# A change to a kernel

A Trainium2 kernel in raw Bass. Each change is traced through the code before it is run; then its result is given, and at the end why.

## The inputs

From the reference program:

~~~python
D_MODEL = 1024
BATCH = 1
SEQ = 512
DEPTH = 1
DEC_BATCH = 8
DEC_SEQ = 8
PAST_LEN = 1024
PAGE_SIZE = 128
HEAD_DIM = 64
MIX_WIDTH = D_MODEL
GROUP_WIDTH = MIX_WIDTH // 4
N_GROUP_HEADS = GROUP_WIDTH // HEAD_DIM
H_RWKV = N_GROUP_HEADS
H_FOX = N_GROUP_HEADS
H_MOBA = N_GROUP_HEADS
H_SB = N_GROUP_HEADS
H_ATT = H_FOX + H_MOBA + H_SB
RWKV_DECAY_RANK = 64
RWKV_A_RANK = 64
RWKV_GATE_RANK = 128
N_RWKV_COLS = 3 * GROUP_WIDTH + RWKV_DECAY_RANK + RWKV_A_RANK + RWKV_GATE_RANK
N_IN = N_RWKV_COLS + 3 * H_ATT * HEAD_DIM + H_FOX
D_FF = 4 * D_MODEL
MOBA_BLOCK = 256
MOBA_TOPK = 3
Q_BLOCK = 128
MOBA_Q_BLOCK = 64
RMS_EPS = 1e-6
RWKV_GN_EPS = 64e-5
RWKV_DECAY_OFFSET = 0.5
FORGET_BIAS = 3.0
POOL_NUM = 5
POOL_DEN = 4
kernel_name = 'hybrid_rwkv7_fox_moba_stickbreaking_step'
~~~

The reference program's inputs, by name, type and shape:

~~~text
x_prompt: float32 [1, 512, 1024]
x_sample: float32 [8, 8, 1024]
cache_kv: float32 [1, 80, 128, 2, 12, 64]
cache_logf: float32 [1, 80, 128, 4]
state_wkv: float32 [1, 8, 4, 64, 64]
state_shift: float32 [1, 8, 1024]
page_table: int32 [8, 8]
attn_norm: float32 [1, 1024]
w_in: float32 [1, 1024, 3332]
rwkv_mu: float32 [1, 1024]
rwkv_w0: float32 [1, 256]
rwkv_w_up: float32 [1, 64, 256]
rwkv_a0: float32 [1, 256]
rwkv_a_up: float32 [1, 64, 256]
rwkv_g_up: float32 [1, 128, 256]
rwkv_k_k: float32 [1, 256]
rwkv_k_a: float32 [1, 256]
rwkv_r_k: float32 [1, 4, 64]
rwkv_gn_w: float32 [1, 256]
rwkv_gn_b: float32 [1, 256]
q_norm: float32 [1, 8, 64]
k_norm: float32 [1, 8, 64]
b_forget: float32 [1, 4]
w_out: float32 [1, 1024, 1024]
mlp_norm: float32 [1, 1024]
w_mlp_up: float32 [1, 1024, 4096]
w_mlp_down: float32 [1, 4096, 1024]
~~~

## The kernel

This version passes the check below. Parts that the changes do not touch are left out, as marked.

~~~python
from contextlib import ExitStack
import numpy as np
import concourse.bass as bass
from concourse import mybir
F32 = mybir.dt.float32
I32 = mybir.dt.int32
F32R = mybir.dt.float32r
ALU = mybir.AluOpType
ACT = mybir.ActivationFunctionType
AX = mybir.AxisListType
D = 1024
SEQ, DB, DT = 512, 8, 8
NS = DB * DT
T = SEQ + NS
PAST, PAGE = 1024, 128
NPG = PAST // PAGE
HD = 64
H_ATT = 12
AW = H_ATT * HD
# ... lines 20 to 26 left out
SP_MAX = 30.0
# ... lines 28 to 30 left out
KEYS = PAST + NS
# ... lines 32 to 37 left out
K_ID, K_ONE, K_CAU, K_STR, K_ID64 = 0, 128, 256, 384, 512
N_CST = 576
R_SU, R_IU, R_LEV, R_L1, R_L1T, R_BM = 0, 576, 1152, 1472, 1536, 1600
N_RC = 2112
# ... lines 42 to 48 stand in the diff
    cst = np.zeros((128, N_CST), np.float32)
    cst[:, K_ID:K_ID + 128] = np.eye(128)
    cst[:, K_ONE:K_ONE + 128] = (p[:, None] // 64 == p[None, :] // 64)
    cst[:, K_CAU:K_CAU + 128] = np.where(p[None, :] <= p[:, None], 0, NEG)
    cst[:, K_STR:K_STR + 128] = np.where(p[None, :] < p[:, None], 0, NEG)
# ... lines 54 to 58 left out
    for at, keep in ((R_SU, q[:, None] < t[None, :]), (R_IU, q[:, None] <= t[None, :])):
# ... lines 60 to 72 left out
    for g in range(2):
        for strict in range(2):
            seen = (t[None, :] % DT < r[:, None]) if strict else (t[None, :] % DT <= r[:, None])
            ok = (t[None, :] // DT == 4 * g + owner[:, None]) & seen
            c0 = S_MASK + (2 * g + strict) * 64
# ... lines 78 to 87 left out
def build(nc, d, o):
    ctx = ExitStack()
    with ctx:
        def sb(name, shape, dt=F32):
            return ctx.enter_context(nc.sbuf_tensor(name, shape, dt))
        def sem(name):
            return ctx.enter_context(nc.semaphore(name))
        cst = sb("cst", [128, N_CST])
        rc = sb("rc", [128, N_RC])
        prm = sb("prm", [128, N_PRM])
        NW = 3
        VQ = sb("VQ", [128, 7680])
# ... lines 100 to 102 left out
        with ExitStack() as before:
            W, HM, QK, AR = (before.enter_context(nc.sbuf_tensor(n, shape, F32)) for n, shape in (
# ... lines 105 to 116 left out
        PS = ctx.enter_context(nc.psum_tensor("PS", [128, 8 * 512], F32))
        ident = cst[:, K_ID:K_ID + 128]
        ones_head = cst[:, K_ONE:K_ONE + 128]
        hT = HM
        mixT = HM
        qT, kT = QK[:, 0:6, :], QK[:, 6:12, :]
        xin = VQ[:, 0:5 * D].rearrange("p (t c) -> p t c", t=5)
        V = VQ[:, 0:5 * AW].rearrange("p (t c) -> p t c", t=5)
# ... lines 125 to 153 left out
        nmax = small[:, 192:200]
        rsum = small[:, 200:208]
        rinv = small[:, 208:216]
# ... lines 157 to 162 left out
        onec = small[:, 226:227]
        lfx = small[0:NS, 228:260]
        X4 = VQ[:, 5 * AW:]
        S0 = X4[:, 0:1024].rearrange("p (a b i) -> p a b i", a=2, b=DB)
        hexp = X4[:, 1024:2048].rearrange("p (a b i) -> p a b i", a=2, b=DB)
        uexp = AR[:, 7, 0:1024].rearrange("p (a b i) -> p a b i", a=2, b=DB)
# ... lines 169 to 181 stand in the diff
            ap = Wf[:, w0:w0 + n]
# ... lines 183 to 201 stand in the diff
        at3 = at2 + 3 * KEYS
        KTr = [KTw[:, c, :] for c in range(3)] + [ARf[:, at3:at3 + 512]]
        PTr = [ARf[:, a:a + 3 * 128] for a in (at3 + 512, at1 + KEYS, at1 + KEYS + 3 * 128)]
        assert at1 + KEYS + 6 * 128 <= 7 * 2 * T and at3 + 512 + 3 * 128 <= 16 * 2 * T
        Ys = X4[:, 2048 - AW:2048]
# ... lines 207 to 264 left out
        rw_done = sem("rw_done")
# ... lines 266 to 271 left out
        cb_ready = sem("cb_ready")
        s_ps = sem("s_ps")
        s_ev = sem("s_ev")
# ... lines 275 to 287 stand in the diff
        qbd_ready = sem("qbd_ready")
        call_ready = sem("call_ready")
        zh_ev = sem("zh_ev")
# ... lines 291 to 300 left out
        spv_ps = sem("spv_ps")
# ... lines 302 to 319 left out
        w_lo = sem("w_lo")
        y_ps = sem("y_ps")
        y_ready = sem("y_ready")
# ... lines 323 to 330 stand in the diff
        w_dn = d["w_mlp_down"][0].rearrange("(k p) c -> p k c", p=128)
        QC = 384
        QW = [QC] * 5 + [QC + 4]
        pieces = [w_in[:, :, g * 512:(g + 1) * 512] for g in range(2)]
        G_ORDER = [0, 1, 4, 2, 3, 5]
        G_AT = [G_ORDER.index(g) for g in range(6)]
# ... lines 337 to 359 left out
        def w_wait(eng, n):
            eng.wait_ge(in_w[n % NW], 16 * (n // NW + 1))
# ... lines 362 to 377 left out
        def page_at(eng, n):
            return bass.ds(eng.value_load(pt_sb[0:1, n:n + 1], min_val=0, max_val=d["cache_kv"].shape[1] - 1), 1)
# ... lines 380 to 382 left out
        for lev in range(5):
            STEPS += [(f"{k}{lev}", a) for k in (("W", "dX", "dXT") if lev < 4 else ("W", "dXT")) for a in (0, 1)]
        STEPS += [(k, a) for k in ("T1", "HT", "H", "G", "MT", "N") for a in (0, 1)]
# ... lines 386 to 404 stand in the diff
                out += less[i * len(less) // len(items):(i + 1) * len(less) // len(items)]
            return out
        ORDER = []
        for n in range(A_FROM):
            ORDER.append(("R", n))
            if n in (1, 5, 9):
                ORDER.append(("L", (n - 1) // 4))
        ORDER += beside([("R", n) for n in range(A_FROM, len(STEPS))], 0, A_BESIDE)
        ORDER += [("B", 0), ("G", 0)]
# ... lines 414 to 420 stand in the diff
            stage.append(("K", NU_K + u))
# ... lines 422 to 432 stand in the diff
            return s, g, p, x
        block = ctx.enter_context(nc.Block())
        @block.sync
        def _(sp):
            for i, (t0, nr) in enumerate(TILES):
                sp.dma_start(xin[0:nr, i, :], xrows(i)).then_inc(in_x[i], 16)
            sp.dma_start(cst[:, :], d["cst"]).then_inc(in_const, 16)
# ... lines 440 to 443 left out
            def load_w(n):
                if n >= NW:
                    sp.wait_ge(*used(n - NW))
                sp.dma_start(wview(n), pieces[n]).then_inc(in_w[n % NW], 16)
# ... lines 448 to 457 left out
            sp.dma_start(knorm, d["k_norm"].rearrange("l h d -> l (h d)").to_broadcast([128, 512])).then_inc(in_kn, 16)
# ... lines 459 to 461 left out
            sp.dma_start(Wf[:, prompt_c:prompt_c + N_PC], d["pcst"]).then_inc(in_pc, 16)
            sp.wait_ge(tr_ps, 20)
            sp.wait_ge(k_out, 16 * 10)
            sp.dma_start(X4[:, 0:1024], d["s0"]).then_inc(in_s0, 16)
            sp.wait_ge(in_const, 16 * 4)
            for n in range(DB * NPG):
# ... lines 468 to 488 stand in the diff
            for q in range(2):
                load_mlp(q)
            sp.wait_ge(stored, 16 * 12)
# ... lines 492 to 503 left out
        def _(pool):
# ... lines 505 to 507 left out
            for g in (2, 3):
                pool.wait_ge(qk_normed, 5 * (g + 1))
                for i, (t0, nr) in enumerate(TILES):
                    c0 = (g - 2) * QC
                    pool.dma_start(orows("kv", i, c0, c0 + QC), ring[0:nr, g % 2, i, :]).then_inc(k_out, 16)
            pool.wait_ge(qkv_ev, 30)
            for i, (t0, nr) in enumerate(TILES):
                pool.dma_start(orows("kv", i, AW, 2 * AW), V[0:nr, i, :]).then_inc(stored, 16)
            pool.wait_ge(logf_ready, 1)
            for i, (t0, nr) in enumerate(TILES):
                pool.dma_start(orows("logf", i, 0, 4), logf[0:nr, 4 * i:4 * i + 4]).then_inc(stored, 16)
            pool.wait_ge(rw_done, 1)
            pool.dma_start(o["wkv_prompt"], X4[:, 3648:3776]).then_inc(stored, 16)
# ... lines 521 to 532 stand in the diff
            pe.wait_ge(in_const, 16 * 4)
            for i, (t0, nr) in enumerate(TILES):
# ... lines 535 to 537 left out
                base = (i % 2) * 1024
# ... lines 539 to 563 left out
            def turn_qk(g):
                for t, (t0, nr) in enumerate(TILES):
# ... lines 566 to 569 left out
                    base = (6 + r % 2) * 512
# ... lines 571 to 574 left out
            def head_sums(j0, slot_n):
                for a in range(2):
# ... lines 577 to 579 left out
                    src = slot(slot_n)[:, a, :]
# ... lines 581 to 592 left out
            for j in range(6):
                if j >= 2:
                    pe.wait_ge(lora_ev, j - 1)
                rows = (slice(0, 64), slice(64, 128), slice(0, 128))[j // 2]
# ... lines 597 to 632 left out
            def rwkv_products():
# ... lines 634 to 663 left out
                for a in range(2):
                    base = begin("N", a, "G")
# ... lines 666 to 682 left out
                for a in range(2):
                    base = begin("U", a)
# ... lines 685 to 692 left out
                for a in range(2):
                    base = begin("Y", a, "U")
                    for c in range(NCH):
# ... lines 696 to 698 left out
                        if c == 8:
                            for h in (slice(0, 64), slice(64, 128)):
                                for b in range(DB):
                                    c0 = SEQ + b * DT
# ... lines 703 to 708 left out
                for a in range(2):
                    base = begin("SS", a)
# ... lines 711 to 723 left out
            def log_sums(n):
                if n == 1:
# ... lines 726 to 730 left out
                    mm(PS[0:32, 2560:2560 + NS], lfx, ident[0:NS, 0:NS], start=True, stop=True).then_inc(lt_ps, 1)
                if n == 2:
                    pe.wait_ge(cT_ready, 1)
                    pe.wait_ge(lfn_ready, 1)
                    pe.wait_ge(in_pc, 16)
                    for h in range(4):
# ... lines 737 to 790 stand in the diff
            def forget(g, k0, n):
                mm(z_part(0, n), rc[0:32, S_HB + 128 * g:S_HB + 128 * (g + 1)], Call[:, k0:k0 + n], start=True, stop=False)
# ... lines 793 to 807 left out
            def score_new(g):
                for x in range(3):
                    if x == 0:
                        pe.wait_ge(zh_ev, NPG * (g + 1))
# ... lines 812 to 817 left out
            def turn_probs(g, j):
                n = NJ * g + j
                nk = min(128, KEYS - j * 128)
# ... lines 821 to 824 left out
                for x in range(3):
                    last = turn(PS[0:nk, 3 * 512 + x * 128:3 * 512 + (x + 1) * 128], Z[g][x][:, j * 128:j * 128 + nk], ident)
                last.then_inc(spt_ps, 1)
            def times_values(g, j):
                n = NJ * g + j
                nk = min(128, KEYS - j * 128)
# ... lines 831 to 837 stand in the diff
                    else:
                        pe.wait_ge(cb_ready, 4)
# ... lines 840 to 846 stand in the diff
                last.then_inc(spv_ps, 1)
            def turn_result(g):
                pe.wait_ge(ys_ready, 3 * g + 3)
                for i in range(6):
                    last = turn(PS[:, 6 * 512 + i * 128:6 * 512 + (i + 1) * 128], Ys[:, i * 128:(i + 1) * 128], ident)
                last.then_inc(yt_ps, 1)
            rwkv = rwkv_products()
            for what, i in ORDER:
                if what == "R":
# ... lines 856 to 873 stand in the diff
                    pe.wait_ge(qbd_ready, 1)
                    pe.wait_ge(call_ready, 1)
                elif what == "K":
# ... lines 877 to 879 left out
                elif what == "N":
                    score_keys(NU_K * (i + 1) - 1)
                    score_new(i)
                elif what == "V":
                    g, j = divmod(i, NJ + 1)
                    if j < NJ:
                        turn_probs(g, j)
                    if j:
# ... lines 888 to 894 stand in the diff
                w_wait(pe, P_OUT + g)
                for t, (t0, nr) in enumerate(TILES):
# ... lines 897 to 899 left out
                    for k in range(KT):
                        last = mm(PS[0:nr, (n % 8) * 512:(n % 8 + 1) * 512], mixT[:, k, t0:t0 + nr],
# ... lines 902 to 904 left out
            for i, (t0, nr) in enumerate(TILES):
# ... lines 906 to 908 left out
                base = (i % 2) * 1024
# ... lines 910 to 964 left out
        def _(act):
            steps = [0]
            def link(ins):
                steps[0] += 1
                ins.then_inc(a_step, 1)
                act.wait_ge(a_step, steps[0])
# ... lines 971 to 980 left out
            def take(g):
                for t, (t0, nr) in enumerate(TILES):
# ... lines 983 to 985 left out
                    src = PS[0:nr, (n % 4) * 512:(n % 4) * 512 + QC]
# ... lines 987 to 993 left out
                    f(ring[0:nr, g % 2, t, :], src, ACT.Copy).then_inc(qkv_ev, 1)
# ... lines 995 to 998 left out
                    f(sqtmp[0:nr, r % 3, 0:nh * HD], ring[0:nr, g % 2, t, 0:nh * HD], ACT.Square).then_inc(sq_ready, 1)
            def deviations(g):
                act.wait_ge(sq_used, 5 * (g + 1))
                f(qrs, qss, ACT.Sqrt, scale=1.0 / HD, bias=eps).then_inc(qstd_ready, 1)
# ... lines 1003 to 1008 left out
            for j in range(6):
                act.wait_ge(lora_ps, j + 1)
                dst = halves(slot((8, 9, 10)[j // 2])[:, j % 2, :])
                if j < 4:
                    c = (C_W0, C_A0)[j // 2] + j % 2
                    f(dst, pair(2 + j % 2), ACT.Sigmoid, bias=prm[:, c:c + 1]).then_inc(lora_ev, 1)
                else:
                    f(dst, pair(2 + j % 2), ACT.Copy).then_inc(lora_ev, 1)
# ... lines 1017 to 1023 left out
            for dst, src, sign in ((1, 1, 1.0), (2, 0, 1.0), (3, 0, -1.0), (7, 7, 1.0)):
                f(slot(dst), slot(src), ACT.Exp, scale=sign).then_inc(exp_out, 1)
            take(3)
            deviations(3)
            take(5)
            act.wait_ge(logf_in, 1)
# ... lines 1030 to 1065 stand in the diff
                    if m >= 4:
                        act.wait_ge(kt_used, m - 3)
                    f(KTr[m % 4], PS[:, (m % 2) * 512:(m % 2 + 1) * 512], ACT.Copy).then_inc(kt_ev, 1)
            def softplus(g):
                act.wait_ge(z_low, g + 1)
                link(f(T1, T1, ACT.Exp))
                f(T1, T1, ACT.Ln, bias=1.0).then_inc(z_ln, 1)
            def soft_exp(g, x):
                act.wait_ge(z_max, 2 * g + x + 1)
                f(Z[g][x], Z[g][x], ACT.Exp, bias=zmax[:, 3 * g + x:3 * g + x + 1],
                  accum_out=zsum[:, 2 * g + x:2 * g + x + 1]).then_inc(z_exp, 1)
            def stick_exp(g):
                act.wait_ge(z_sb, g + 1)
                f(Z[g][2], Z[g][2], ACT.Exp, bias=zmax[:, 3 * g + 2:3 * g + 3]).then_inc(z_exp, 1)
            def take_result(g):
                act.wait_ge(spv_ps, NJ * (g + 1))
                act.wait_ge(zr_ready, g + 1)
                for x in range(3):
                    src = PS[:, 6 * 512 + x * 256:6 * 512 + (x + 1) * 256]
                    scale = zinv[:, 2 * g + x:2 * g + x + 1] if x < 2 else 1.0
                    f(Ys[:, x * 256:(x + 1) * 256], src, ACT.Copy, scale=scale).then_inc(ys_ready, 1)
            def place_result(g):
                act.wait_ge(yt_ps, g + 1)
                c0 = SEQ + g * NG_B * DT
                src = PS[:, 6 * 512:6 * 512 + 6 * 128].rearrange("p (x k b h q) -> p x k b h q", x=3, k=2, b=NG_B, h=4)
                for k in range(2):
                    for hf in range(2):
                        rows = slice(64 * hf, 64 * hf + 64)
# ... lines 1094 to 1106 stand in the diff
                        f(cb[:, h, :], PS[:, (4 + h) * 512:(5 + h) * 512], ACT.Copy).then_inc(cb_ready, 1)
                elif (what, i) == ("G", 0):
                    act.wait_ge(c_ev, len(STEPS))
                    f(slot(3), slot(3), ACT.Sqrt, bias=gneps).then_inc(gnstd_ready, 1)
                    nc.scalar.preload_act_table_set("natural_log_exp_and_others")
                elif what == "K":
# ... lines 1113 to 1124 left out
            def split_hi(q):
# ... lines 1126 to 1130 left out
                f(WH[:, q % 2, :], Wraw[:, q % 2, :], ACT.Copy).then_inc(w_hi, 1)
# ... lines 1132 to 1134 left out
            for i, (t0, nr) in enumerate(TILES):
                act.wait_ge(o_ev, 6 + i)
                f(xs[0:nr, i, :], x2[0:nr, i, :], ACT.Square, accum_out=ssq[0:nr, i:i + 1]).then_inc(x2_ssq, 1)
                act.wait_ge(x2_ssq, i + 1)
                f(rstd[:, i:i + 1], ssq[:, i:i + 1], ACT.Sqrt, scale=1.0 / D, bias=eps).then_inc(x2_std, 1)
            for i, (t0, nr) in enumerate(TILES):
                act.wait_ge(h2_f, i + 1)
                f(h2H[:, :, t0:t0 + nr], h2f[:, i % 2, :, 0:nr], ACT.Copy).then_inc(h2_hi, 1)
# ... lines 1143 to 1160 left out
        def _(dve):
            steps = [0]
            def link(ins):
                steps[0] += 1
                ins.then_inc(v_step, 1)
                dve.wait_ge(v_step, steps[0])
            tt, ts, stt = nc.vector.tensor_tensor, nc.vector.tensor_scalar, nc.vector.scalar_tensor_tensor
            copy, red, recip = nc.vector.tensor_copy, nc.vector.tensor_reduce, nc.vector.reciprocal
            MUL, ADD, SUB, MAX, MIN = ALU.mult, ALU.add, ALU.subtract, ALU.max, ALU.min
# ... lines 1170 to 1341 left out
            def rwkv_steps():
# ... lines 1343 to 1386 left out
                for a in range(2):
# ... lines 1388 to 1391 left out
                    src = take("MT", a)
# ... lines 1393 to 1403 left out
                for c in range(1, 8):
                    n = AT[f"seq{c}", 0]
                    dve.wait_ge(c_ps, n + 1)
                    src = PS[:, (n % 2) * 1024:(n % 2) * 1024 + 128].rearrange("p (a i) -> p a i", a=2)
                    dst = chunked(5)[:, :, c + 1, :] if c < 7 else sfin
                    tt(dst, src, chunked(3)[:, :, c, :], ADD).then_inc(c_ev, 1)
                    yield
                for a in range(2):
                    src = take("U", a)
# ... lines 1413 to 1415 left out
                for a in range(2):
                    copy(slot(6)[:, a, :], take("Y", a)).then_inc(c_ev, 1)
# ... lines 1418 to 1424 left out
                for a in range(2):
                    link(tt(S0[:, a], S0[:, a], pc[:, a, 8:16].unsqueeze(2).to_broadcast([128, DB, 64]), MUL))
                    src = take("SS", a)
                    tt(S0[:, a], S0[:, a], src[:, 0:512].rearrange("p (b i) -> p b i", b=DB), ADD).then_inc(c_ev, 1)
# ... lines 1429 to 1435 left out
                for a in range(2):
                    dve.wait_ge(c_ps, AT["GV", a] + 1)
                    ts(halves(slot(3)[:, a, :]), pair(AT["GV", a] % 2), 1.0 / HD, None, MUL).then_inc(c_ev, 1)
                    yield
            def rwkv_end():
# ... lines 1441 to 1446 left out
                for a in range(2):
                    link(ts(slot(6)[:, a, :], slot(6)[:, a, :], col(C_GW + a), col(C_GB + a), MUL, ADD))
                yield
                link(tt(slot(6), slot(6), slot(13), ADD))
# ... lines 1451 to 1500 stand in the diff
                    for hf in range(2):
                        rows = slice(64 * hf, 64 * hf + 64)
                        q0 = 16 * k + 8 * hf
                        ins = copy(qbd[rows, k:6:2, :, q0:q0 + 8],
                                   qT[rows, k:6:2, SEQ:T].rearrange("p j (b q) -> p j b q", b=DB))
                        if (k, hf) != (1, 1):
                            link(ins)
                ins.then_inc(qbd_ready, 1)
                dve.wait_ge(in_lf, 16 * DB * NPG)
                dve.wait_ge(in_sc, 16)
                nc.vector.tensor_tensor_scan(Call, onec[0:32].to_broadcast([32, KEYS]), Call, 0.0, MUL, ADD).then_inc(call_ready, 1)
            def take_scores(s):
# ... lines 1513 to 1516 left out
                for x in range(3):
                    ins = copy(Z[g][x][:, p * PAGE:(p + 1) * PAGE], PS[:, 2 * 512 + x * 128:2 * 512 + (x + 1) * 128])
                    if x < 2:
                        link(ins)
                ins.then_inc(zh_ev, 1)
            def take_new(g):
                dve.wait_ge(zn_ps, g + 1)
                for x in range(3):
                    c0 = S_MASK + (2 * g + (x == 2)) * 64
                    ins = tt(Z[g][x][:, PAST:KEYS], PS[:, 2 * 512 + x * 128:2 * 512 + x * 128 + NS], rc[:, c0:c0 + NS], ADD)
                    if x < 2:
                        link(ins)
                ins.then_inc(zn_ev, 1)
            def top_scores(g):
                zf, zm, zs = Z[g]
                dve.wait_ge(zh_ev, NPG * (g + 1))
# ... lines 1533 to 1536 left out
                red(zmax[:, 3 * g:3 * g + 1], zf, AX.X, MAX, negate=True).then_inc(z_max, 1)
            def choose_blocks(g):
# ... lines 1539 to 1547 left out
                red(zmax[:, 3 * g + 1:3 * g + 2], zm, AX.X, MAX, negate=True).then_inc(z_max, 1)
            def stick_scores(g):
# ... lines 1550 to 1555 left out
                ts(zmax[:, 3 * g + 2:3 * g + 3], T1[:, KEYS - 1:KEYS], -1.0, None, MUL).then_inc(z_sb, 1)
            def invert_sums(g):
                dve.wait_ge(z_exp, 3 * g + 2)
                recip(zinv[:, 2 * g:2 * g + 2], zsum[:, 2 * g:2 * g + 2]).then_inc(zr_ready, 1)
            def take_turned_p(g, j):
                n = NJ * g + j
                nk = min(128, KEYS - j * 128)
                dve.wait_ge(spt_ps, n + 1)
                if n >= 3:
                    dve.wait_ge(spv_ps, n - 2)
                copy(PTr[n % 3][0:nk, :], PS[0:nk, 3 * 512:3 * 512 + 3 * 128]).then_inc(spt_ev, 1)
            rwkv, norm = rwkv_steps(), rwkv_end()
            for what, i in ORDER:
                if what == "R":
                    next(rwkv)
                elif what == "L":
# ... lines 1572 to 1584 stand in the diff
                    if i % NU_K and i % 3 == 0:
                        take_scores(i // 3 - 1)
                elif what == "N":
                    take_scores(NPG * (i + 1) - 1)
                    take_new(i)
                elif what == "S":
# ... lines 1591 to 1602 left out
            for n in range(10):
# ... lines 1604 to 1607 left out
                tt(x, x, PS[0:nr, (n % 8) * 512:(n % 8 + 1) * 512], ADD).then_inc(o_ev, 1)
# ... lines 1609 to 1617 left out
            def take_h2(i):
                t0, nr = TILES[i]
                base = (i % 2) * 1024
# ... lines 1621 to 1653 left out
def kernel(**inputs):
# ... lines 1655 to 1657 left out
    cst, rc, sc, pcst = constants()
# ... lines 1659 to 1672 left out
    arrays.update(cst=cst, rc=rc, sc=sc, pcst=pcst, prm=prm)
# ... lines 1674 to 1691 left out
~~~

## The check

Each version is built for the chip and then run in the instruction-level simulator with its race detector on. The run must end, and the outputs must be finite and agree with the reference within bounds. A version can fail by a data race, a semaphore race, a deadlock, NaN or inf, wrong values, a read of memory that it has not written, or a refusal by the build. The simulator fills memory that was never written with NaN and refuses most reads of bytes that still belong to an earlier tile.

## Change 1, to the kernel above

~~~diff
--- before.py
+++ after.py
@@ -42,7 +42,7 @@
 S_MASK, S_HB, S_IOTA, S_QBD = 0, 256, 512, 516
 N_SC = S_QBD
 NG_B = 4
-A_FROM, A_BESIDE = 46, 14
+A_FROM, A_BESIDE = 12, 9
 N_PC = 512 + 64
 def constants():
     p = np.arange(128)
@@ -169,13 +169,12 @@
         sfin = X4[:, 3648:3776].rearrange("p (a i) -> p a i", a=2)
         def pages(at):
             return ARf[:, at:at + NG_B * AW].rearrange("p (r c) -> p r c", r=NG_B)
-        Kr = [pages(0), pages(7 * 2 * T)]
-        Vr = [pages(NG_B * AW), pages(7 * 2 * T + NG_B * AW)]
+        ring4 = [pages(at) for at in (0, 7 * 2 * T, NG_B * AW, 7 * 2 * T + NG_B * AW)]
         at1, at2 = 2 * NG_B * AW, 7 * 2 * T + 2 * NG_B * AW
         Call = X4[0:32, 2048:2048 + KEYS]
         cT = X4[0:4, 3136:3136 + SEQ]
         qbd = rc[:, S_QBD:S_QBD + 6 * DB * 32].rearrange("p (j b q) -> p j b q", j=6, b=DB)
-        NP_ = 5
+        NP_ = 3
         w0 = 0
         def wpart(n, shape_str=None, **kw):
             nonlocal w0
@@ -183,19 +182,18 @@
             w0 += n
             return ap.rearrange(shape_str, **kw) if shape_str else ap
         cb = wpart(4 * SEQ, "p (h k) -> p h k", h=4)
-        P4 = wpart(4 * 512, "p (r k) -> p r k", r=4)
-        Pp = [P4[:, r, :] for r in range(4)] + [X4[:, 3136:3648]]
+        T1p = wpart(2 * 512, "p (h k) -> p h k", h=2)
+        PTp = wpart(2 * 512, "p (h k) -> p h k", h=2)
         KTw = wpart(3 * 512, "p (r k) -> p r k", r=3)
         Zw = wpart(2 * KEYS, "p (r k) -> p r k", r=2)
         w0 = 4096 + 3 * 2 * T
         prompt_c = w0
         hot = wpart(512)
         own = wpart(NS)
+        w0 = 2 * 4096
+        Pp = wpart(NP_ * 2 * 512, "p (r h k) -> p r h k", r=NP_, h=2)
         T2p = wpart(520)
-        PTp = wpart(2 * 512, "p (r k) -> p r k", r=2)
-        Ya = wpart(2 * AW, "p (r k) -> p r k", r=2)
-        T1p = wpart(2 * 512, "p (r k) -> p r k", r=2)
-        assert w0 <= NW * 4096 and 4096 + 3 * 512 + 2 * KEYS <= prompt_c + N_PC
+        assert w0 <= NW * 4096 and 4096 + 3 * 512 + 2 * KEYS <= 2 * 4096
         Z = [[ARf[:, at2:at2 + KEYS], ARf[:, at2 + KEYS:at2 + 2 * KEYS], ARf[:, at1:at1 + KEYS]],
              [Zw[:, 0, :], Zw[:, 1, :], X4[:, 0:KEYS]]]
         T1 = ARf[:, at2 + 2 * KEYS:at2 + 3 * KEYS]
@@ -275,13 +273,13 @@
         a_in = sem("a_in")
         a_mid = sem("a_mid")
         sb_in = sem("sb_in")
-        p_out = sem("p_out")
+        p_exp = sem("p_exp")
+        p_norm = sem("p_norm")
+        p_stick = sem("p_stick")
         pt_ps = sem("pt_ps")
         pt_ev = sem("pt_ev")
         pv_ps = sem("pv_ps")
         pv_ev = sem("pv_ev")
-        mt_ps = sem("mt_ps")
-        mt_ev = sem("mt_ev")
         kt_ps = sem("kt_ps")
         kt_ev = sem("kt_ev")
         kt_used = sem("kt_used")
@@ -323,8 +321,8 @@
         in_x = [sem(f"in_x{i}") for i in range(5)]
         in_w = [sem(f"in_w{i}") for i in range(NW)]
         in_raw = [sem(f"in_raw{i}") for i in range(2)]
-        in_k = [sem(f"in_k{i}") for i in range(2)]
-        in_v = [sem(f"in_v{i}") for i in range(2)]
+        in_k = [sem(f"in_k{i}") for i in range(4)]
+        in_v = [sem(f"in_v{i}") for i in range(4)]
         w_in = d["w_in"][0].rearrange("(k p) c -> p k c", p=128)
         w_out = d["w_out"][0].rearrange("(k p) c -> p k c", p=128)
         w_up = d["w_mlp_up"][0].rearrange("(k p) c -> p k c", p=128)
@@ -386,19 +384,16 @@
         STEPS += [(f"seq{c}", 0) for c in range(1, 8)]
         STEPS += [(k, a) for k in ("U", "Y", "SS", "GM", "GV") for a in (0, 1)]
         AT = {s: n for n, s in enumerate(STEPS)}
-        UNITS = [(qt, h) for qt in range(4) for h in range(H_ATT)]
+        UNITS = [(qt, j) for qt in range(4) for j in range(H_ATT // 2)]
         NU = len(UNITS)
         def is_sb(u):
-            return 0 <= u < NU and UNITS[u][1] >= 8
-        NA, NG = NU + 8, 6
+            return 0 <= u < NU and UNITS[u][1] >= 4
+        NA, NG = NU + 2, 6
         NB_G = DB // NG_B
         NU_K = NPG * 3
         NJ = NPG + 1
-        def parts(i):
-            turned = i >= 18 and (i - 18) % 12 < 2
-            return [("A", i)] + [("Y", 2 * ((i - 18) // 12) + (i - 18) % 12)] * turned + [("a", i)]
         def beside(items, first, n):
-            less = [part for i in range(first, first + n) for part in parts(i)]
+            less = [(part, i) for i in range(first, first + n) for part in ("As", "Ap", "Ay")]
             out = []
             for i, item in enumerate(items):
                 out.append(item)
@@ -414,7 +409,7 @@
         stage = [("K", u) for u in range(NU_K)]
         for n in range(NG):
             stage.insert(n + (n + 1) // 2, ("G", n + 1))
-        ORDER += beside(stage + [("N", 0), ("S", 0)], A_BESIDE, 16)
+        ORDER += beside(stage + [("N", 0), ("S", 0)], A_BESIDE, 7)
         stage = []
         chain = [("P", 0), ("M", 0), ("X", 0), ("Q", 0), ("X", 1), ("X", 2)]
         for u in range(NU_K):
@@ -422,11 +417,33 @@
             stage += chain[u:u + 1]
             if u >= NU_K // 2 and u % 3 != 0:
                 stage.append(("V", 2 * (u // 3 - NPG // 2) + u % 3 - 1))
-        ORDER += beside(stage, A_BESIDE + 16, 18)
+        ORDER += beside(stage, A_BESIDE + 7, 7)
         stage = [("N", 1), ("V", NPG), ("S", 1), ("P", 1), ("V", NJ), ("M", 1), ("F", 0), ("X", 3), ("Q", 1), ("T", 0),
                  ("X", 4), ("X", 5)]
-        ORDER += beside(stage, A_BESIDE + 34, NA - A_BESIDE - 34)
+        ORDER += beside(stage, A_BESIDE + 14, NA - A_BESIDE - 14)
         ORDER += [("V", NJ + 1 + j) for j in range(NJ + 1)] + [("F", 1), ("T", 1)]
+        PAGES = [(ORDER.index(("K", 3 * s)), "K", s) for s in range(NB_G * NPG)]
+        PAGES += [(ORDER.index(("V", g * (NJ + 1) + p + 1)), "V", g * NPG + p) for g in range(NB_G) for p in range(NPG)]
+        PAGES = [(kind, s) for at, kind, s in sorted(PAGES)]
+        def page_home(kind, s):
+            return ring4[PAGES.index((kind, s)) % 4]
+        def page_wait(eng, kind, s):
+            n = PAGES.index((kind, s))
+            landed = in_k if kind == "K" else in_v
+            eng.wait_ge(landed[n % 4], 64 * sum(k == kind for k, x in PAGES[n % 4:n + 1:4]))
+        def load_pages(eng, kind, s):
+            n = PAGES.index((kind, s))
+            g, p = divmod(s, NPG)
+            landed = in_k if kind == "K" else in_v
+            if n >= 4:
+                was, before = PAGES[n - 4]
+                if was == "K":
+                    eng.wait_ge(kt_ps, 6 * (before + 1))
+                else:
+                    eng.wait_ge(spv_ps, NJ * (before // NPG) + before % NPG + 1)
+            for bb in range(NG_B):
+                src = d["cache_kv"][0, page_at(eng, (NG_B * g + bb) * NPG + p), :, int(kind == "V"), :, :]
+                eng.dma_start(ring4[n % 4][:, bb, :], src.rearrange("n t h c -> (n t) (h c)")).then_inc(landed[n % 4], 16)
         def unit_of(u):
             s, x = divmod(u, 3)
             g, p = divmod(s, NPG)
@@ -468,21 +485,16 @@
                 b, p = divmod(n, NPG)
                 sp.dma_start(Call[4 * b:4 * b + 4, p * PAGE:(p + 1) * PAGE],
                              d["logf_t"][page_at(sp, n), :, :].rearrange("n h t -> (n h) t")).then_inc(in_lf, 16)
-            def load_k(s):
-                g, p = divmod(s, NPG)
-                if s >= 2:
-                    sp.wait_ge(kt_ps, 6 * (s - 1))
-                for bb in range(NG_B):
-                    src = d["cache_kv"][0, page_at(sp, (NG_B * g + bb) * NPG + p), :, 0, :, :].rearrange("n t h c -> (n t) (h c)")
-                    sp.dma_start(Kr[s % 2][:, bb, :], src).then_inc(in_k[s % 2], 16)
             sp.wait_ge(c_ps, AT["U", 1] + 1)
-            load_k(0)
+            load_pages(sp, "K", 0)
             sp.wait_ge(masked_ready, 2)
             sp.dma_start(rc[:, 0:N_SC], d["sc"]).then_inc(in_sc, 16)
             sp.wait_ge(c_ps, AT["SS", 1] + 1)
-            for s in range(1, NB_G * NPG):
-                load_k(s)
-            sp.wait_ge(mt_ps, 8)
+            load_pages(sp, "K", 1)
+            sp.wait_ge(rw_done, 1)
+            for s in range(2, NB_G * NPG):
+                load_pages(sp, "K", s)
+            sp.wait_ge(pv_ps, NU)
             for m in range(P_OUT, P_OUT + 2):
                 load_w(m)
             sp.wait_ge(spv_ps, NB_G * NJ)
@@ -521,12 +533,7 @@
             pool.dma_start(o["wkv_sample"], X4[:, 0:1024]).then_inc(stored, 16)
             pool.wait_ge(in_const, 16 * 4)
             for s in range(NB_G * NPG):
-                g, p = divmod(s, NPG)
-                if s >= 2:
-                    pool.wait_ge(spv_ps, NJ * ((s - 2) // NPG) + (s - 2) % NPG + 1)
-                for bb in range(NG_B):
-                    src = d["cache_kv"][0, page_at(pool, (NG_B * g + bb) * NPG + p), :, 1, :, :].rearrange("n t h c -> (n t) (h c)")
-                    pool.dma_start(Vr[s % 2][:, bb, :], src).then_inc(in_v[s % 2], 16)
+                load_pages(pool, "V", s)
         @block.tensor
         def _(pe):
             mm, turn = nc.tensor.matmul, nc.tensor.transpose
@@ -737,54 +744,51 @@
                         mm(PS[:, (4 + h) * 512:(5 + h) * 512], hot[0:4, h * 128:(h + 1) * 128], cT,
                            start=True, stop=True).then_inc(cb_ps, 1)
             def scores(u):
-                qt, h = UNITS[u]
+                qt, j = UNITS[u]
                 nk = (qt + 1) * 128
+                if u == 0:
+                    pe.wait_ge(cb_ready, 4)
+                if u >= 3:
+                    pe.wait_ge(pv_ev, u - 2)
+                elif u:
+                    pe.wait_ge(s_ev, u)
+                for h in range(2):
+                    rows = slice(64 * h, 64 * h + 64)
+                    last = mm(PS[:, (4 + h) * 512:(4 + h) * 512 + nk], qT[rows, j, qt * 128:(qt + 1) * 128],
+                              kT[rows, j, 0:nk], start=True, stop=True)
+                last.then_inc(s_ps, 1)
+            def turn_p(u):
+                qt, j = UNITS[u]
+                if is_sb(u):
+                    pe.wait_ge(p_stick, 2 * (qt + 1) - (j == 4))
+                else:
+                    pe.wait_ge(p_norm, 4 * qt + j + 1)
+                pe.wait_ge(s_ev, min(u + 3, NU))
                 if u:
-                    pe.wait_ge(s_ev, u)
-                rows = slice(64 * (h % 2), 64 * (h % 2) + 64)
-                mm(PS[:, 4 * 512:4 * 512 + nk], qT[rows, h // 2, qt * 128:(qt + 1) * 128],
-                   kT[rows, h // 2, 0:nk], start=True, stop=True).then_inc(s_ps, 1)
-            def turn_p(u):
-                qt, h = UNITS[u]
-                pe.wait_ge(p_out, u + 1)
-                if u >= 1:
                     pe.wait_ge(pv_ev, u)
-                n = turned_before(u)
-                if n:
-                    pe.wait_ge(mt_ev, n)
-                base = 5 * 512
-                for j in range(qt + 1):
-                    last = turn(PS[:, base + j * 128:base + (j + 1) * 128], Pp[u % NP_][:, j * 128:(j + 1) * 128], ident)
-                last.then_inc(pt_ps, 1)
+                for h in range(2):
+                    for k in range(qt + 1):
+                        last = turn(PS[:, (4 + h) * 512 + k * 128:(4 + h) * 512 + (k + 1) * 128],
+                                    Pp[:, u % NP_, h, k * 128:(k + 1) * 128], ident)
+                    last.then_inc(pt_ps, 1)
             def times_v(u):
-                qt, h = UNITS[u]
-                pe.wait_ge(pt_ev, u + 1)
-                c0 = 5 * 512
-                for j in range(qt + 1):
-                    last = mm(PS[:, c0:c0 + 64], PTp[:, u % 2, j * 128:(j + 1) * 128], V[:, j, h * HD:(h + 1) * HD],
-                              start=(j == 0), stop=(j == qt))
+                qt, j = UNITS[u]
+                pe.wait_ge(pt_ev, 2 * (u + 1))
+                for k in range(qt + 1):
+                    for h in range(2):
+                        last = mm(PS[64 * h:64 * h + 64, 4 * 512:4 * 512 + 128], V[:, k, (2 * j + h) * HD:(2 * j + h + 1) * HD],
+                                  PTp[:, h, k * 128:(k + 1) * 128], start=(k == 0), stop=(k == qt))
                 last.then_inc(pv_ps, 1)
-            def turned_before(u):
-                i = u + 5
-                return 0 if i < 18 else 2 * ((i - 18) // 12) + min((i - 18) % 12, 1) + 1
-            def turn_y(n):
-                pe.wait_ge(pv_ev, min(12 * (n // 2) + 13 + n % 2, NU))
-                if n:
-                    pe.wait_ge(mt_ev, n)
-                for j in range(3):
-                    c0 = (3 * (n % 2) + j) * 128
-                    last = turn(PS[:, 5 * 512 + j * 128:5 * 512 + (j + 1) * 128], Ya[:, n // 2 % 2, c0:c0 + 128], ident)
-                last.then_inc(mt_ps, 1)
             def turn_keys(u):
                 s, g, p, x = unit_of(u)
                 if x == 0:
-                    pe.wait_ge(in_k[s % 2], 64 * (s // 2 + 1))
+                    page_wait(pe, "K", s)
                 for m in (2 * u, 2 * u + 1):
                     if m >= 2:
                         pe.wait_ge(kt_ev, m - 1)
                     for bb in range(NG_B):
                         last = turn(PS[:, (m % 2) * 512 + bb * 128:(m % 2) * 512 + (bb + 1) * 128],
-                                    Kr[s % 2][:, bb, (m % 6) * 128:(m % 6 + 1) * 128], ident)
+                                    page_home("K", s)[:, bb, (m % 6) * 128:(m % 6 + 1) * 128], ident)
                     last.then_inc(kt_ps, 1)
             def z_part(x, n=128):
                 return PS[:, 2 * 512 + x * 128:2 * 512 + x * 128 + n]
@@ -831,7 +835,7 @@
                 s = NPG * g + j
                 pe.wait_ge(spt_ev, n + 1)
                 if j < NPG:
-                    pe.wait_ge(in_v[s % 2], 64 * (s // 2 + 1))
+                    page_wait(pe, "V", s)
                 if j == 0:
                     if g:
                         pe.wait_ge(yt_ev, 4 * g)
@@ -840,7 +844,7 @@
                 for x in range(3):
                     for bb in range(NG_B):
                         rows = slice(32 * bb, 32 * bb + 32)
-                        v = Vr[s % 2][:, bb, x * 256:(x + 1) * 256] if j < NPG else V[0:NS, 4, x * 256:(x + 1) * 256]
+                        v = page_home("V", s)[:, bb, x * 256:(x + 1) * 256] if j < NPG else V[0:NS, 4, x * 256:(x + 1) * 256]
                         last = mm(PS[rows, 6 * 512 + x * 256:6 * 512 + (x + 1) * 256],
                                   PTr[n % 3][0:nk, x * 128 + 32 * bb:x * 128 + 32 * bb + 32], v,
                                   start=(j == 0 and x != 1), stop=(j == NPG), skip_group_check=True)
@@ -856,18 +860,15 @@
                     next(rwkv)
                 elif what == "L":
                     log_sums(i)
-                elif what == "A":
-                    if i == 0:
-                        pe.wait_ge(cb_ready, 4)
-                    if 0 <= i - 6 < NU:
-                        times_v(i - 6)
-                elif what == "Y":
-                    turn_y(i)
-                elif what == "a":
-                    if 0 <= i - 5 < NU:
-                        turn_p(i - 5)
+                elif what == "As":
                     if i < NU:
                         scores(i)
+                elif what == "Ap":
+                    if i >= 2:
+                        turn_p(i - 2)
+                elif what == "Ay":
+                    if i >= 2:
+                        times_v(i - 2)
                 elif what == "B":
                     pe.wait_ge(c_ev, len(STEPS))
                     pe.wait_ge(in_sc, 16)
@@ -888,7 +889,7 @@
                         times_values(g, j - 1)
                 elif what == "T":
                     turn_result(i)
-            pe.wait_ge(mt_ev, 8)
+            pe.wait_ge(pv_ev, NU)
             pe.wait_ge(yt_ev, 4 * NB_G)
             pe.wait_ge(rw_done, 1)
             for g in range(2):
@@ -1030,36 +1031,35 @@
             nc.scalar.preload_act_table_set("natural_log_exp_and_others")
             link(f(ftmp, ftmp, ACT.Exp))
             f(ftmp, ftmp, ACT.Ln, bias=1.0).then_inc(logf_a, 1)
-            n_sb = [0]
             def take_p(u):
-                if 0 <= u < NU:
-                    nk = (UNITS[u][0] + 1) * 128
-                    act.wait_ge(pt_ps, u + 1)
-                    if u >= 2:
-                        act.wait_ge(pv_ps, u - 1)
-                    f(PTp[:, u % 2, 0:nk], PS[:, 5 * 512:5 * 512 + nk], ACT.Copy).then_inc(pt_ev, 1)
-            def take_y(n):
-                act.wait_ge(mt_ps, n + 1)
-                f(mixT[:, 2 + 3 * (n % 2):5 + 3 * (n % 2), n // 2 * 128:(n // 2 + 1) * 128],
-                  PS[:, 5 * 512:5 * 512 + 384].rearrange("p (j t) -> p j t", j=3), ACT.Copy).then_inc(mt_ev, 1)
+                nk = (UNITS[u][0] + 1) * 128
+                if u:
+                    act.wait_ge(pv_ps, u)
+                for h in range(2):
+                    act.wait_ge(pt_ps, 2 * u + h + 1)
+                    f(PTp[:, h, 0:nk], PS[:, (4 + h) * 512:(4 + h) * 512 + nk], ACT.Copy).then_inc(pt_ev, 1)
             def weigh(u):
-                if 0 <= u < NU:
-                    nk = (UNITS[u][0] + 1) * 128
-                    bias = nmax[:, u % 8:u % 8 + 1]
-                    x = Pp[u % NP_][:, 0:nk]
+                qt, j = UNITS[u]
+                nk = (qt + 1) * 128
+                if is_sb(u):
+                    act.wait_ge(sb_in, 2 * (qt + 1) - (j == 4))
+                else:
+                    act.wait_ge(a_in, u + 1)
+                for h in range(2):
+                    x = Pp[:, u % NP_, h, 0:nk]
+                    c = u % 4 * 2 + h
                     if is_sb(u):
-                        n_sb[0] += 1
-                        act.wait_ge(sb_in, n_sb[0])
-                        f(x, x, ACT.Exp, bias=bias).then_inc(p_out, 1)
+                        ins = f(x, x, ACT.Exp, bias=nmax[:, c:c + 1])
                     else:
-                        act.wait_ge(a_in, u + 1)
-                        f(x, x, ACT.Exp, bias=bias, accum_out=rsum[:, u % 8:u % 8 + 1]).then_inc(p_out, 1)
+                        ins = f(x, x, ACT.Exp, bias=nmax[:, c:c + 1], accum_out=rsum[:, c:c + 1])
+                    if h == 0:
+                        link(ins)
+                ins.then_inc(p_stick if is_sb(u) else p_exp, 1)
             def soften(u):
-                if is_sb(u):
-                    t1 = T1p[:, u % 2, 0:(UNITS[u][0] + 1) * 128]
-                    act.wait_ge(a_in, u + 1)
-                    link(f(t1, t1, ACT.Exp))
-                    f(t1, t1, ACT.Ln, bias=1.0).then_inc(a_mid, 1)
+                t1 = T1p[:, :, 0:(UNITS[u][0] + 1) * 128]
+                act.wait_ge(a_in, u + 1)
+                link(f(t1, t1, ACT.Exp))
+                f(t1, t1, ACT.Ln, bias=1.0).then_inc(a_mid, 1)
             def take_keys(u):
                 for m in (2 * u, 2 * u + 1):
                     act.wait_ge(kt_ps, m + 1)
@@ -1094,13 +1094,16 @@
                         dst = mixT[rows, 2 + k:8:2, c0:c0 + NG_B * DT].rearrange("p x (b q) -> p x b q", b=NG_B)
                         f(dst, src[rows, :, k, :, 2 * k + hf, :], ACT.Copy).then_inc(yt_ev, 1)
             for what, i in ORDER:
-                if what == "A":
-                    take_p(i - 6)
-                    weigh(i - 4)
-                elif what == "Y":
-                    take_y(i)
-                elif what == "a":
-                    soften(i - 2)
+                if what == "As":
+                    if 1 <= i <= NU and not is_sb(i - 1):
+                        weigh(i - 1)
+                elif what == "Ap":
+                    if i >= 2:
+                        take_p(i - 2)
+                    if is_sb(i):
+                        soften(i)
+                    if is_sb(i - 1):
+                        weigh(i - 1)
                 elif (what, i) == ("L", 2):
                     for h in range(4):
                         act.wait_ge(cb_ps, h + 1)
@@ -1451,50 +1454,56 @@
                 yield
                 tt(mixT[:, 0:2, :], slot(6), slot(10), MUL).then_inc(rw_done, 1)
                 yield
-            n_mid = [0]
             def front(u):
-                qt, h = UNITS[u]
+                qt, j = UNITS[u]
                 nk = (qt + 1) * 128
-                z = PS[:, 4 * 512:4 * 512 + nk]
-                x = Pp[u % NP_][:, 0:nk]
+                z = PS[:, 4 * 512:6 * 512].rearrange("p (h k) -> p h k", h=2)[:, :, 0:nk]
+                x = Pp[:, u % NP_, :, 0:nk]
                 dve.wait_ge(s_ps, u + 1)
                 if u >= NP_:
-                    dve.wait_ge(pt_ps, u - NP_ + 1)
-                if h < 4:
-                    tt(x, z, cb[:, h, 0:nk], ADD).then_inc(s_ev, 1)
+                    dve.wait_ge(pt_ps, 2 * (u - NP_ + 1))
+                if j < 2:
+                    tt(x, z, cb[:, 2 * j:2 * j + 2, 0:nk], ADD).then_inc(s_ev, 1)
                 else:
                     copy(x, z).then_inc(s_ev, 1)
                 dve.wait_ge(s_ev, u + 1)
-                m = K_CAU if h < 8 else K_STR
-                link(tt(x[:, nk - 128:nk], x[:, nk - 128:nk], cst[:, m:m + 128], ADD))
-                if h < 8:
-                    red(nmax[:, u % 8:u % 8 + 1], x, AX.X, MAX, negate=True).then_inc(a_in, 1)
+                m = K_CAU if j < 4 else K_STR
+                link(tt(x[:, :, nk - 128:nk], x[:, :, nk - 128:nk],
+                        cst[:, m:m + 128].unsqueeze(1).to_broadcast([128, 2, 128]), ADD))
+                if j < 4:
+                    c = u % 4 * 2
+                    red(nmax[:, c:c + 2], x, AX.X, MAX, negate=True).then_inc(a_in, 1)
                 else:
-                    ts(T1p[:, u % 2, 0:nk], x, SP_MAX, None, MIN).then_inc(a_in, 1)
+                    ts(T1p[:, :, 0:nk], x, SP_MAX, None, MIN).then_inc(a_in, 1)
             def mid(u):
-                qt, h = UNITS[u]
+                qt, j = UNITS[u]
                 nk = (qt + 1) * 128
-                x = Pp[u % NP_][:, 0:nk]
-                t1 = T1p[:, u % 2, 0:nk]
-                n_mid[0] += 1
-                dve.wait_ge(a_mid, n_mid[0])
+                x, t1 = Pp[:, u % NP_, :, 0:nk], T1p[:, :, 0:nk]
+                dve.wait_ge(a_mid, 2 * (qt + 1) - (j == 4))
                 link(tt(t1, x, t1, MAX))
-                link(nc.vector.tensor_tensor_scan(T2p[:, 1:nk + 1], onec.to_broadcast([128, nk]), t1, 0.0, MUL, ADD))
-                link(tt(x, x, T2p[:, 0:nk], ADD))
-                ts(nmax[:, u % 8:u % 8 + 1], T2p[:, nk:nk + 1], -1.0, None, MUL).then_inc(sb_in, 1)
-            def take_out(u):
-                qt, h = UNITS[u]
+                for h in range(2):
+                    c = u % 4 * 2 + h
+                    link(nc.vector.tensor_tensor_scan(T2p[:, 1:nk + 1], onec.to_broadcast([128, nk]), t1[:, h], 0.0, MUL, ADD))
+                    link(tt(x[:, h], x[:, h], T2p[:, 0:nk], ADD))
+                    ins = ts(nmax[:, c:c + 1], T2p[:, nk:nk + 1], -1.0, None, MUL)
+                    if h == 0:
+                        link(ins)
+                ins.then_inc(sb_in, 1)
+            def scale_p(u):
+                qt, j = UNITS[u]
+                c = u % 4 * 2
+                dve.wait_ge(p_exp, 4 * qt + j + 1)
+                link(recip(rinv[:, c:c + 2], rsum[:, c:c + 2]))
+                for h in range(2):
+                    x = Pp[:, u % NP_, h, 0:(qt + 1) * 128]
+                    ins = ts(x, x, rinv[:, c + h:c + h + 1], None, MUL)
+                    if h == 0:
+                        link(ins)
+                ins.then_inc(p_norm, 1)
+            def take_y(u):
+                qt, j = UNITS[u]
                 dve.wait_ge(pv_ps, u + 1)
-                if h == 0 and qt >= 2:
-                    dve.wait_ge(mt_ps, 2 * (qt - 1))
-                src = PS[:, 5 * 512:5 * 512 + 64]
-                dst = Ya[:, qt % 2, h * HD:(h + 1) * HD]
-                if h < 8:
-                    r = rinv[:, u % 8:u % 8 + 1]
-                    link(recip(r, rsum[:, u % 8:u % 8 + 1]))
-                    ts(dst, src, r, None, MUL).then_inc(pv_ev, 1)
-                else:
-                    copy(dst, src).then_inc(pv_ev, 1)
+                copy(mixT[:, 2 + j, qt * 128:(qt + 1) * 128], PS[:, 4 * 512:4 * 512 + 128]).then_inc(pv_ev, 1)
             def build_queries():
                 link(nc.vector.memset(qbd[:, :, :, :], 0.0))
                 for k in range(2):
@@ -1572,13 +1581,17 @@
                     log_sums(i)
                 elif what == "G" and i:
                     next(norm)
-                elif what == "A":
-                    if 0 <= i - 6 < NU:
-                        take_out(i - 6)
-                    if is_sb(i - 3):
-                        mid(i - 3)
-                    if 0 <= i - 1 < NU:
-                        front(i - 1)
+                elif what == "As":
+                    if is_sb(i - 1):
+                        mid(i - 1)
+                    if i < NU:
+                        front(i)
+                elif what == "Ap":
+                    if 1 <= i <= NU and not is_sb(i - 1):
+                        scale_p(i - 1)
+                elif what == "Ay":
+                    if i >= 2:
+                        take_y(i - 2)
                 elif what == "B":
                     build_queries()
                 elif what == "K":
~~~

### Trace

1. The diff, in order.
- `A_FROM, A_BESIDE` becomes 12, 9, so the slice that holds the first attention parts starts at R step 12.
- `ring4` merges the K and V page buffers, with `in_k` and `in_v` growing to four each.
- `NP_` = 3. `T1p`, `PTp`, `Pp` and `T2p` move inside `Wf`, and `Ya` goes.
- `p_out` splits into `p_exp`, `p_norm` and `p_stick`. `mt_ps` and `mt_ev` go.
- `UNITS` are head pairs (24), NA = 26, with parts As, Ap, Ay.
- `PAGES`, `page_home`, `page_wait` and `load_pages` are new.
- SP waits for `rw_done` before K2 and for `pv_ps` NU before the output weights.
- PE, ACT and DVE unit code uses banks 4 and 5. PV is written transposed and copied straight to `mixT`.

2. Layout of `Wf` (12288 columns). `cb` 0–2048, `T1p` –3072, `PTp` –4096, `KTw` –5632, `Zw` –7808, `hot` 7552–8064, `own` –8128, `Pp` 8192–11264, `T2p` –11784. The first assert has 11784 ≤ 12288, the second 7808 ≤ 8192. `Zw` over `hot` is unchanged, and `hot` is read only for `cb` at L2. No new space is taken.

3. Schedule. L items come at R1, R5 and R9, all below 12, so `cb` precedes As 0. `scores(0)` waits `cb_ready` 4, which also frees bank 4 and 5 of the ACT reads. RWKV bases printed are `(n % 2) * 1024`, so banks 0–3. The three slices are 9 + 7 + 7, then NA − 23 = 3 steps, 26 in all.

4. Banks 4 and 5. Can `scores(i)` overwrite a result? Before it PE ran `times_v(i-3)` into bank 4, read by `take_y(i-3)`, which raises `pv_ev` to i-2: exactly the wait `pv_ev, u - 2`. For u = 1, 2 it waits `s_ev` u. `turn_p(0)` waits `s_ev` 3; `turn_p(10)` waits 13, the scores of unit 12 last written; `turn_p(23)` waits min(26, 24) = 24. `times_v(u)` overwrites bank 4 after `pt_ev` 2(u+1), so ACT has read both banks. ACT reads bank 4 while PE turns into bank 5, which are different banks. Each handover has its wait.

5. Row tiles. The two score matmuls contract rows 0–63 and 64–127, different row tiles, but go to banks 4 and 5, so the same-bank rule for row tiles in the Trainium skill's PSUM page is not met by accident.

6. Do the interleaved groups in `times_v` destroy each other? h = 0 writes partitions 0–63 and h = 1 writes 64–127 of bank 4, both with start at k = 0. The Trainium skill's PSUM page says `first_mm` clears bits per bank and per 32-partition quadrants written, so the groups are independent. `skip_group_check` is absent here. `times_values` has it, but there x = 0 and x = 1 share bank and quadrants. How the group check sees partition halves is not printed.

7. Shapes. V gives 128 × 64 as stationary, `PTp` 128 keys × 128 queries moving, output 64 × 128 at partition 64h. Chunk 2 + j holds heads 2j, 2j+1, the same chunk that turning `Ya` gave. `front` reads `[128, 2, nk]` from two banks with one PSUM input; `cb[:, 2 * j:2 * j + 2, 0:nk]` matches for j < 2. The reduction gives `[128, 2]` into `nmax[:, c:c + 2]`, c ≤ 6.

8. Normalisation. Softmax P is now scaled on its query partitions by `rinv` before turning, and `rsum` has two columns written by the two Exp calls, the first linked and the second signalling `p_exp`. Stick units need no scale. The value is the old one.

9. Counts. `p_norm` and `p_exp` use 4qt + j + 1: unit 6 (qt 1, j 0) needs 5, after four. `p_stick`, `a_mid`, `sb_in`: j = 4 gives 2qt + 1, j = 5 gives 2qt + 2. The last is 8. `a_in` rises once a unit in both branches.

10. Deadlock at step 5? DVE: `mid(4)` needs `a_mid` from `soften(4)` at ACT Ap 4, then `front(5)`. ACT As 5 skips unit 4; Ap 5 does `take_p(3)`, whose `turn_p(3)` needs `p_norm` 4 from DVE Ap 4 and `s_ev` 6 from `front(5)`, then `soften(5)`, then `weigh(4)` after `sb_in` 1. All sources are earlier or on another queue's earlier part. At step 25 only `turn_p(23)`, `take_p(23)`, `times_v(23)` and `take_y(23)` remain, fed by `weigh(23)` at Ap 24.

11. Buffer reuse. `front(u)` waits `pt_ps` 2(u − 2), meaning both turns of unit u − 3 are finished, so `Pp` slot u % 3 is free. `T1p` is single: `front(5)` follows `mid(4)`, whose uses of t1 were linked. `PTp` is rewritten after `pv_ps` u. `nmax` columns return after four units, behind the same chain. `T2p` is rewritten for h = 1 after the linked add and the linked `ts`.

12. `PAGES`. K0–K12 are n 0–12, V0 13, K13 14, V1 15, V2 16, K14 17, V3 18, V4 19, K15 20, V5–V7 21–23, V8–V15 24–31. V0 waits `kt_ps` 60 (K9). K14 waits `spv_ps` 1, raised at ("V", 1), before K14's first turn. K15 waits `spv_ps` 3, raised at ("V", 3) ahead of it. V5 waits `kt_ps` 90, reached before ("V", 6). Both loading queues meet these in order. Each batch adds 64 to a semaphore of its kind and slot; K14 (n = 17) in slot 1 counts K1, K5, K9, K14 and skips V0, giving 256.

13. First pages. K0 and K1 keep their homes and waits. K2 and K3 take the old V places, now after `wait_ge(rw_done, 1)`. Does that stall? `rw_done` comes by G6, ahead of K6 in the order, where page 2 is first turned. No cycle.

14. Removed waits. `mt_ps` 8 guarded `Ya`; now `pv_ps` NU shows `PTp`, `Pp`, `T1p` and `cb` are finished with. PE's `mt_ev` 8 becomes `pv_ev` NU, covering the `mixT` writes.

15. Open places. `take_y(0)` now writes `mixT` during the R steps, where the old first write came after them. PE has finished the projections that read `hT`, and whether a scratch view aliases `HM` is in left-out lines. The same holds for scratch in `Wf` from 8192 during the R steps. The write of zero into `T2p` column 0, now at 11264 rather than 8128, is left out too. No printed line contradicts them.

16. Weighing. No fault follows from the printed lines. The riskiest new access is the reuse of bank 4 for scores, turned P and PV; it closes with `pe.wait_ge(s_ev, min(u + 3, NU))`, `pt_ev` 2(u+1) and `pv_ev` u − 2. The remaining doubt is the earlier start over hidden aliases, which would show as a race. The forecast is a pass.

Verdict before the run: it passes the check (chance of passing: 77 in 100).

### Result

The version passed the check. It also gave the right result on a Trainium2 chip.

## Why change 1 passed

A near version failed with a data race:

~~~text
PsumBankConflict: PSUM bank conflict (core 0): PE WRITE(PS) and the earlier DVE READ(PS) both use PSUM bank 4, partitions 0-31, and nothing orders them: the earlier instruction is DVE instruction #553 and engine PE is only synchronized with DVE instructions through #550.
Prior Instruction I-11743 : DVE TensorCopy wait:S[pv_ps]>=22 out=[dt.float32@HM_set+3264:[[4608, 128], [1, 128]]] in=[dt.float32@PS_set+2048:[[4096, 128], [1, 128]]]  update:S[pv_ev]++1
[cut]
~~~

From that version to this one:

~~~diff
--- before.py
+++ after.py
@@ -765,4 +765,6 @@
                     pe.wait_ge(p_norm, 4 * qt + j + 1)
                 pe.wait_ge(s_ev, min(u + 3, NU))
+                if u:
+                    pe.wait_ge(pv_ev, u)
                 for h in range(2):
                     for k in range(qt + 1):
~~~

Bank 4 holds the scores, then the turned P, then the value product. `take_y(u)` reads that product and raises `pv_ev` to u + 1. `turn_p(u)` writes banks 4 and 5, so it must follow `take_y(u - 1)`.

Up to unit 21 another line already gives that order. `scores(u + 2)` comes before `turn_p(u)` in PE order, and its `pe.wait_ge(pv_ev, u - 2)` then asks for `pv_ev` u. With NU = 24 the last scores are `scores(23)`, which wait for only 21. `turn_p(22)` and `turn_p(23)` have no later scores in front of them. `s_ev` 24 and `p_stick` do not show that `take_y(21)` or `take_y(22)` has read bank 4.

The line that closes this is `pe.wait_ge(pv_ev, u)` under `if u:` in `turn_p`, asking for 22 and then 23. The near version lacks it. Its message names a DVE TensorCopy with `wait:S[pv_ps]>=22`, updating `pv_ev`: that is `take_y(21)`. The PE write is not named by instruction; it is likely the first turn of `turn_p(22)`.

The message gives the checker's rule: PE and DVE use of one bank and partition range must be ordered. The Trainium skill's PSUM page says the same of bank and quadrant on the chip. The near version on a chip: not run.

The trace in hindsight. Step 4 came nearest: its `pv_ev` wait in `scores` really covers units up to 21. It then checked `turn_p(23)` only against `s_ev` 24 and never quoted `pe.wait_ge(pv_ev, u)` in `turn_p`.

Step 16 is false where it says the bank 4 reuse "closes with" `s_ev`, `pt_ev` 2(u+1) and "`pv_ev` u − 2". Those three leave `turn_p(22)` and `turn_p(23)` unordered after `take_y(21)` and `take_y(22)`; the last `pv_ev` value asked by scores is 21, while 22 and 23 are needed.

Step 6 left the group check open; the run accepted the two partition halves. Step 15 rested on left-out lines about aliases and the zero in `T2p`; the pass shows no fault there in the run.

To carry over. When a pipelined loop shares a PSUM bank and a later unit's wait orders an earlier unit's writes, check the last units, where no later unit is issued, and find the wait that orders them by itself.
